# A change to a kernel

A Trainium2 kernel in Tile. Each change is traced through the code before it is run; then its result is given, and at the end why.

## The inputs

From the reference program:

~~~python
D_MODEL = 1024
BATCH = 1
SEQ = 512
DEPTH = 2
HEAD_DIM = 64
N_HEADS = D_MODEL // HEAD_DIM
N_HEADS_A = N_HEADS // 4
N_HEADS_B = N_HEADS // 4
N_HEADS_C = N_HEADS - N_HEADS_A - N_HEADS_B
WIDTH_A = N_HEADS_A * HEAD_DIM
WIDTH_B = N_HEADS_B * HEAD_DIM
WIDTH_C = N_HEADS_C * HEAD_DIM
DIFF_DIM = HEAD_DIM // 2
ROPE_THETA = 500000.0
ROPE_FRACTION = 4
Q_BLOCK = 128
MOBA_BLOCK = 256
MOBA_TOPK = 3
MOBA_Q_CHUNK = 32
DILATED_PATTERNS = ((128, 1), (512, 4), (2048, 16))
SW_BLOCK = 128
D_FF = ((8 * D_MODEL // 3 + 255) // 256) * 256
CONV_WIDTH = 3
EPS = 1e-6
NEG_INF = -1e30
kernel_name = 'hybrid_diff_moba_dilated_block'
_drawn_inputs = setup_inputs
def setup_inputs(seed: int = 0) -> dict:
    key = jax.random.key(seed)
    ks = jax.random.split(key, 16)
    nrm = jax.random.normal
    return {
        'x': nrm(ks[0], (BATCH, SEQ, D_MODEL), jnp.float32),
        'positions': jnp.broadcast_to(jnp.arange(SEQ, dtype=jnp.int32)[None, :], (BATCH, SEQ)),
        'g_mix': 1.0 + 0.02 * nrm(ks[1], (DEPTH, D_MODEL), jnp.float32),
        'w_in': nrm(ks[2], (DEPTH, D_MODEL, 3 * D_MODEL), jnp.float32) * D_MODEL ** -0.5,
        'w_out': nrm(ks[3], (DEPTH, D_MODEL, D_MODEL), jnp.float32) * D_MODEL ** -0.5,
        'lambda_q1': 0.1 * nrm(ks[4], (DEPTH, DIFF_DIM), jnp.float32),
        'lambda_k1': 0.1 * nrm(ks[5], (DEPTH, DIFF_DIM), jnp.float32),
        'lambda_q2': 0.1 * nrm(ks[6], (DEPTH, DIFF_DIM), jnp.float32),
        'lambda_k2': 0.1 * nrm(ks[7], (DEPTH, DIFF_DIM), jnp.float32),
        'g_diff': 1.0 + 0.02 * nrm(ks[8], (DEPTH, HEAD_DIM), jnp.float32),
        'g_ffn': 1.0 + 0.02 * nrm(ks[9], (DEPTH, D_MODEL), jnp.float32),
        'w_up': nrm(ks[10], (DEPTH, D_MODEL, 2 * D_FF), jnp.float32) * D_MODEL ** -0.5,
        'conv_w': nrm(ks[11], (DEPTH, CONV_WIDTH, 2 * D_FF), jnp.float32) * CONV_WIDTH ** -0.5,
        'conv_b': 0.01 * nrm(ks[12], (DEPTH, 2 * D_FF), jnp.float32),
        'w_down': nrm(ks[13], (DEPTH, D_FF, D_MODEL), jnp.float32) * D_FF ** -0.5,
        'g_final': 1.0 + 0.02 * nrm(ks[14], (D_MODEL,), jnp.float32),
    }
def setup_inputs(seed=0):
    import zlib
    import numpy as np
    out = dict(_drawn_inputs(seed))
    spreads = {}
    factors = {'g_mix': 2.684,
     'lambda_q2': 6.561,
     'g_diff': 4.505,
     'g_ffn': 2.777,
     'conv_b': 5.673,
     'g_final': 2.871}
    for name, (base, spread) in spreads.items():
        noise = np.random.default_rng([zlib.crc32(name.encode()), seed]).standard_normal(out[name].shape)
        drawn = base * np.exp(spread * noise) if base else spread * noise
        out[name] = __import__('jax').numpy.asarray(drawn.astype(out[name].dtype))
    for name, factor in factors.items():
        out[name] = (out[name] * factor).astype(out[name].dtype)
    return out
~~~

## The kernel

This version passes the check below. Parts that the changes do not touch are left out, as marked.

~~~python
import math
from collections import deque
from contextlib import ExitStack
import numpy as np
import concourse.bass as bass
import concourse.tile as tile
from concourse import mybir
from concourse._compat import with_exitstack
F = mybir.dt.float32
FR = mybir.dt.float32r
I32 = mybir.dt.int32
AF = mybir.ActivationFunctionType
OP = mybir.AluOpType
S, D, DEPTH, DFF = 512, 1024, 2, 2816
NT = S // 128
KD = D // 128
NF = DFF // 128
HALF = NF // 2
EPS = 1e-6
THETA = 500000.0
NEG = -1e30
SC64 = 64.0 ** -0.5
SC32 = 32.0 ** -0.5
MAGIC = 1.5 * 2.0 ** 23
PI_IN = 3.1415925
RAW_BUFS, HL_BUFS, PAGES, QUADS = 3, 4, 23, 10
def _two_pi_parts():
    c1 = 6.25
    c2 = 34.0 / 1024.0
    rest = 2.0 * math.pi - c1 - c2
    e = math.floor(math.log2(abs(rest)))
    c3 = round(rest * 2.0 ** (4 - e)) * 2.0 ** (e - 4)
    return c1, c2, c3, rest - c3
def _inv_freq(rot):
    half = rot // 2
    j = np.arange(half, dtype=np.float32) * np.float32(2.0) / np.float32(rot)
    return np.power(np.float32(THETA), -j).astype(np.float32)
# ... lines 38 to 48 left out
def kernel_body(
# ... lines 50 to 65 left out
    w_down: bass.AP,
    g_final: bass.AP,
    rope_c: bass.AP,
    out: bass.AP,
):
    nc = tc.nc
    V, A, G, T = nc.vector, nc.scalar, nc.gpsimd, nc.tensor
    const = ctx.enter_context(tc.tile_pool(name="const", bufs=1))
    sb = ctx.enter_context(tc.tile_pool(name="sb", bufs=1))
    pp = ctx.enter_context(tc.tile_pool(name="pp", bufs=1, space=bass.MemoryType.PSUM))
    ctx.enter_context(tc.manual_schedule())
    def page(name, dtype=F, shape=(128, 512)):
        return sb.tile(list(shape), dtype, name=name, tag="pg", bufs=PAGES)
    def quad(name, dtype=FR):
        return sb.tile([128, 4, 512], dtype, name=name, tag="quad", bufs=QUADS)
    def bank(name, dtype=F, shape=(128, 512)):
        return pp.tile(list(shape), dtype, name=name, tag="ps", bufs=8)
    def stat(name, n=8):
        return sb.tile([128, 8], F, name=name, tag="stat", bufs=24)[:, :n]
    units = []
    def add_tok(w, l, rows, pieces):
        for r in rows:
            units.append(("t", w, l, r, pieces))
    def add_feat(w, l, c0):
        units.append(("f", w, l, c0, None))
    KTILES = [(0, 2), (2, 2), (4, 2), (6, 2)]
    DOWN = [[(0, 2), (2, 2), (4, 2), (6, 2), (8, 2), (10, 1)],
# ... lines 93 to 117 left out
    def emit_dma():
        u = n_dma[0]
        if u >= len(units):
            return
        n_dma[0] += 1
        kind, w, l, a, pieces = units[u]
        if kind == "t":
            k0, n = a
            raw = sb.tile([128, 2, 512], F, name="raw", tag="raw", bufs=RAW_BUFS)
            o = 0
            for c0, nc_ in pieces:
                nc.sync.dma_start(
                    out=raw[:, 0:n, o:o + nc_],
                    in_=w[l, k0 * 128:(k0 + n) * 128, c0:c0 + nc_].rearrange("(k p) c -> p k c", p=128))
                o += nc_
        else:
            raw = sb.tile([128, KD, 128], F, name="raw", tag="raw", bufs=RAW_BUFS)
            nc.sync.dma_start(out=raw, in_=w[l, :, a:a + 128].rearrange("(k p) c -> p k c", p=128))
        raws[u] = raw
    def emit_split():
        u = n_split[0]
        if u >= len(units):
            return
        while n_dma[0] <= u:
            emit_dma()
        n_split[0] += 1
        raw = raws.pop(u)
        kind, _, _, a, _ = units[u]
        shape = [128, 2, 512] if kind == "t" else [128, KD, 128]
        hi = sb.tile(shape, FR, name="whi", tag="whi", bufs=HL_BUFS)
        lo = sb.tile(shape, FR, name="wlo", tag="wlo", bufs=HL_BUFS)
        n = a[1] if kind == "t" else KD
        A.copy(hi[:, 0:n], raw[:, 0:n])
        V.tensor_tensor(out=lo[:, 0:n], in0=raw[:, 0:n], in1=hi[:, 0:n], op=OP.subtract)
        his[u], los[u] = hi, lo
        emit_dma()
    def use(n=1, ahead=2):
        u0 = n_used[0]
        n_used[0] += n
        while n_split[0] < min(len(units), u0 + max(n, 1 + ahead)):
            emit_split()
        return [(his.pop(u), los.pop(u)) for u in range(u0, u0 + n)]
    now, credit, ratio = [0.0], [0.0], [0.0]
# ... lines 161 to 163 left out
        def __init__(self, cost, fn, deps=()):
            self.cost, self.fn, self.deps, self.done = cost, fn, deps, None
        def ready(self, force):
            for s, lat in self.deps:
                if s.done is None or (not force and now[0] < s.done + lat):
                    return False
            return True
    def push(kind, cost, fn, deps=()):
        s = Step(cost, fn, tuple(deps))
        queues[kind].append(s)
        return s
    def run_one(force=False):
        for f in ([False, True] if force else [False]):
            for q in queues.values():
# ... lines 178 to 184 left out
        return False
    def tick(us):
        now[0] += us
        credit[0] = min(credit[0] + us * ratio[0], 2.0)
        while credit[0] > 0 and run_one():
            pass
    def drain(step):
        while step.done is None:
            assert run_one(True)
    X = [[const.tile([128, 512], F, name=f"x{t}_{c}") for c in range(2)] for t in range(NT)]
    def load_x(t):
        for c in range(2):
            nc.sync.dma_start(out=X[t][c], in_=x[0, t * 128:(t + 1) * 128, c * 512:(c + 1) * 512])
    gbc = {}
    def load_g(key, src):
        g = [page("gbc") for _ in range(2)]
        for c in range(2):
            s = src[c * 512:(c + 1) * 512]
            nc.sync.dma_start(out=g[c], in_=bass.AP(tensor=s.tensor, offset=s.offset, ap=[[0, 128], [1, 512]]))
        gbc[key] = g
    load_x(0)
    load_g(("mix", 0), g_mix[0])
    emit_dma()
    load_x(1)
    emit_dma()
    load_x(2)
    emit_dma()
    load_x(3)
    emit_dma()
    jp = const.tile([128, 128], I32, name="jp")
    G.iota(jp, pattern=[[1, 128]], base=0, channel_multiplier=-1)
    ident = const.tile([128, 128], F, name="ident")
    V.tensor_scalar(out=ident, in0=jp, scalar1=0.0, scalar2=None, op0=OP.is_equal)
    identr = const.tile([128, 128], FR, name="identr")
    V.tensor_copy(identr, ident)
    eps_t = const.tile([128, 1], F, name="eps_t")
    V.memset(eps_t, EPS)
    halfpi = const.tile([128, 1], F, name="halfpi")
    V.memset(halfpi, math.pi / 2)
    c_pos_t = const.tile([128, NT], I32, name="c_pos_t")
    nc.gpsimd.dma_start(out=c_pos_t, in_=positions[0].rearrange("(t p) -> p t", p=128))
    ropec = const.tile([128, 4], F, name="ropec")
    nc.gpsimd.dma_start(out=ropec, in_=rope_c)
    lam_in = const.tile([128, 4, DEPTH * 32], F, name="lam_in")
    for i, s in enumerate((lambda_q1, lambda_k1, lambda_q2, lambda_k2)):
        nc.gpsimd.dma_start(out=lam_in[:, i, :],
                            in_=bass.AP(tensor=s.tensor, offset=s.offset, ap=[[0, 128], [1, DEPTH * 32]]))
    gd = const.tile([128, DEPTH], F, name="gd")
    for l in range(DEPTH):
        for h in range(2):
            nc.gpsimd.dma_start(out=gd[64 * h:64 * h + 64, l:l + 1],
                                in_=g_diff[l:l + 1, :].rearrange("a p -> p a"))
    CP = _two_pi_parts()
    def sincos(ang, k, r, sin, cos, sign):
        V.tensor_scalar(out=k, in0=ang, scalar1=1.0 / (2.0 * math.pi), scalar2=MAGIC, op0=OP.mult, op1=OP.add)
        V.tensor_scalar(out=k, in0=k, scalar1=MAGIC, scalar2=None, op0=OP.subtract)
        src = ang
        for c in CP:
            V.scalar_tensor_tensor(out=r, in0=k, scalar=-c, in1=src, op0=OP.mult, op1=OP.add)
            src = r
        V.tensor_scalar(out=r, in0=r, scalar1=PI_IN, scalar2=-PI_IN, op0=OP.min, op1=OP.max)
        A.activation(sin, r, AF.Sin, scale=sign)
        V.scalar_tensor_tensor(out=k, in0=r, scalar=-1.0, in1=r, op0=OP.mult, op1=OP.max)
        A.activation(cos, k, AF.Sin, scale=-1.0, bias=halfpi)
    cc_t = const.tile([128, NT, 8], F, name="cc_t")
    sn_t = const.tile([128, NT, 8], F, name="sn_t")
    def rope_tokens():
        inv = _inv_freq(8)
        pos = stat("pos_t", NT)
        V.tensor_copy(pos, c_pos_t)
        ang = const.tile([128, NT, 4], F, name="ang_t")
        k = const.tile([128, NT, 4], F, name="k_t")
        r = const.tile([128, NT, 4], F, name="r_t")
        for j in range(4):
            V.tensor_scalar(out=ang[:, :, j], in0=pos, scalar1=float(inv[j]), scalar2=None, op0=OP.mult)
        sincos(ang, k, r, sn_t[:, :, 4:8], cc_t[:, :, 0:4], 1.0)
        V.tensor_copy(cc_t[:, :, 4:8], cc_t[:, :, 0:4])
        V.tensor_scalar(out=sn_t[:, :, 0:4], in0=sn_t[:, :, 4:8], scalar1=-1.0, scalar2=None, op0=OP.mult)
    cos_f = const.tile([128, 512], F, name="cos_f")
    sin_f = const.tile([128, 512], F, name="sin_f")
    def rope_features():
        pi = page("pos_i", I32)
        s = positions[0]
        nc.gpsimd.dma_start(out=pi, in_=bass.AP(tensor=s.tensor, offset=s.offset, ap=[[0, 128], [1, 512]]))
        ang, k, r = page("ang"), page("k"), page("r")
        V.tensor_copy(k, pi)
        V.tensor_scalar(out=ang, in0=k, scalar1=ropec[:, 0:1], scalar2=None, op0=OP.mult)
        sincos(ang, k, r, sin_f, cos_f, ropec[:, 1:2])
        V.tensor_scalar(out=sin_f, in0=sin_f, scalar1=ropec[:, 2:3], scalar2=None, op0=OP.mult)
        V.tensor_scalar(out=cos_f, in0=cos_f, scalar1=ropec[:, 2:3], scalar2=ropec[:, 3:4],
                        op0=OP.mult, op1=OP.add)
    m_causal = const.tile([128, 512], F, name="m_causal")
    m_dilated = const.tile([128, 512], F, name="m_dilated")
    dist = page("dist", I32)
    G.iota(dist, pattern=[[-1, 512]], base=384, channel_multiplier=1)
    def causal_mask():
        V.tensor_scalar(out=m_causal, in0=dist, scalar1=0.0, scalar2=NEG, op0=OP.is_lt, op1=OP.mult)
    def dilated_mask():
        d, c, w = page("d", I32), page("c"), page("w")
        V.tensor_scalar(out=c, in0=dist, scalar1=128.0, scalar2=None, op0=OP.is_le)
        for m in (3, 15):
            V.tensor_scalar(out=d, in0=dist, scalar1=m, scalar2=None, op0=OP.bitwise_and)
            V.tensor_scalar(out=w, in0=d, scalar1=0.0, scalar2=None, op0=OP.is_equal)
            V.tensor_tensor(out=c, in0=c, in1=w, op=OP.add)
        V.tensor_scalar(out=w, in0=dist, scalar1=0.0, scalar2=None, op0=OP.is_ge)
        V.tensor_tensor(out=c, in0=c, in1=w, op=OP.mult)
        V.tensor_scalar(out=m_dilated, in0=c, scalar1=0.0, scalar2=NEG, op0=OP.is_equal, op1=OP.mult)
        for n in (2, 3):
            V.tensor_scalar(out=w, in0=c, scalar1=float(n), scalar2=math.log(n) / SC64,
                            op0=OP.is_equal, op1=OP.mult)
            V.tensor_tensor(out=m_dilated, in0=m_dilated, in1=w, op=OP.add)
    nlam = const.tile([128, DEPTH], F, name="nlam")
    def lambdas():
        e = stat("lam_e", 4)
        scr = page("lam_scr")
        for l in range(DEPTH):
            sl = slice(32 * l, 32 * l + 32)
            for i in range(2):
                V.tensor_tensor_reduce(out=scr[:, 0:32], in0=lam_in[:, 2 * i, sl], in1=lam_in[:, 2 * i + 1, sl],
                                       op0=OP.mult, op1=OP.add, scale=1.0, scalar=0.0,
                                       accum_out=e[:, 2 * l + i:2 * l + i + 1])
        A.activation(e, e, AF.Exp)
        for l in range(DEPTH):
            lam_init = 0.8 - 0.6 * math.exp(-0.3 * l)
            V.tensor_tensor(out=nlam[:, l:l + 1], in0=e[:, 2 * l + 1:2 * l + 2], in1=e[:, 2 * l:2 * l + 1],
                            op=OP.subtract)
            V.tensor_scalar(out=nlam[:, l:l + 1], in0=nlam[:, l:l + 1], scalar1=-lam_init, scalar2=None, op0=OP.add)
            V.tensor_scalar(out=gd[:, l:l + 1], in0=gd[:, l:l + 1], scalar1=1.0 - lam_init, scalar2=None, op0=OP.mult)
    bones = const.tile([128, 128], F, name="bones")
# ... lines 314 to 316 left out
    convs = {}
    def load_conv(l):
        n = 2 * NF
        r1 = page("cv1", F, (128, 128))
        r2 = page("cv2", F, (128, 128))
        cw = conv_w[l].rearrange("w (f p) -> (w f) p", p=128)
        cb = conv_b[l].rearrange("(f p) -> f p", p=128)
        nc.gpsimd.dma_start(out=r1, in_=cw[0:128, :])
        nc.gpsimd.dma_start(out=r2[0:3 * n - 128, :], in_=cw[128:3 * n, :])
        nc.gpsimd.dma_start(out=r2[3 * n - 128:4 * n - 128, :], in_=cb)
        convs[l] = (r1, r2)
    def make_conv(l):
        r1, r2 = convs[l]
        m = 8 * NF - 128
        b = bank("cvp")
        T.transpose(b[:, 0:128], r1, ident)
        T.transpose(b[:, 128:128 + m], r2[0:m, :], ident[0:m, 0:m])
        t = sb.tile([128, 8 * NF], F, name="conv", tag="conv", bufs=1)
        A.copy(t, b[:, 0:8 * NF])
        convs[l] = t
    ssum = {}
    def square(t, c):
        if t not in ssum:
            ssum[t] = stat("ss", 2)
        scr = page("sqs")
        A.activation(scr, X[t][c], AF.Square, accum_out=ssum[t][:, c:c + 1])
    def rstd_of(t):
        ss = ssum.pop(t)
        r = stat("rstd", 4)
        V.tensor_scalar(out=r[:, 0:1], in0=ss[:, 0:1], scalar1=ss[:, 1:2], scalar2=1.0 / D, op0=OP.add, op1=OP.mult)
        A.activation(r[:, 1:2], r[:, 0:1], AF.Ln, bias=eps_t)
        A.activation(r[:, 1:2], r[:, 1:2], AF.Exp, scale=-0.5)
        y = r[:, 1:2]
        V.scalar_tensor_tensor(out=r[:, 2:3], in0=r[:, 0:1], scalar=EPS, in1=y, op0=OP.add, op1=OP.mult)
        V.tensor_scalar(out=r[:, 2:3], in0=r[:, 2:3], scalar1=y, scalar2=-0.5, op0=OP.mult, op1=OP.mult)
        V.tensor_scalar(out=r[:, 3:4], in0=r[:, 2:3], scalar1=1.5, scalar2=y, op0=OP.add, op1=OP.mult)
        return r[:, 3:4]
    hn = {}
    def norm(t, key):
        r = rstd_of(t)
        hn[t] = [page("hn") for _ in range(2)]
        for c in range(2):
            V.scalar_tensor_tensor(out=hn[t][c], in0=X[t][c], scalar=r, in1=gbc[key][c], op0=OP.mult, op1=OP.mult)
    hT = {}
    def new_hT():
        hT["hi"] = [quad("hTh") for _ in range(2)]
        hT["lo"] = [quad("hTl") for _ in range(2)]
    def hT_of(t):
        h = hn.pop(t)
        for c in range(2):
            b = bank("htp", F, (128, 4, 128))
            for k in range(4):
                T.transpose(b[:, k, :], h[c][:, 128 * k:128 * k + 128], ident)
            hi = hT["hi"][c][:, :, 128 * t:128 * t + 128]
            lo = hT["lo"][c][:, :, 128 * t:128 * t + 128]
            A.copy(hi, b)
            V.tensor_tensor(out=lo, in0=b, in1=hi, op=OP.subtract)
        now[0] += 0.9
    def three(o, ah, al, bh, bl, first, last):
        T.matmul(o, lhsT=ah, rhs=bh, start=first, stop=False)
        T.matmul(o, lhsT=ah, rhs=bl, start=False, stop=False)
        T.matmul(o, lhsT=al, rhs=bh, start=False, stop=last)
    def tok_mm(o, act, t, wts, ks, first, last):
        n = sum(len(k) for k in ks)
        i = 0
        for (wh, wl), kk in zip(wts, ks):
            for j, k in enumerate(kk):
                ah, al = act(k)
                sl = slice(128 * t, 128 * t + 128)
                three(o, ah[:, sl], al[:, sl], wh[:, j, :], wl[:, j, :], first and i == 0, last and i == n - 1)
                i += 1
        return n * 0.65
    def act_h(k):
        return hT["hi"][k // 4][:, k % 4, :], hT["lo"][k // 4][:, k % 4, :]
    def tok_group(name, evac, joint_first=False, hooks=None):
        banks = [bank(name) for _ in range(NT)]
        if joint_first:
            wts = use(4, 0)
            for t in range(NT):
                if hooks:
                    hooks(t)
                us = tok_mm(banks[t], act_h, t, wts, [(0, 1), (2, 3), (4, 5), (6, 7)], True, True)
                evac(t, banks[t])
                tick(us)
            return
        for i in range(4):
            wts = use()
            for t in range(NT):
                us = tok_mm(banks[t], act_h, t, wts, [(2 * i, 2 * i + 1)], i == 0, i == 3)
                if i == 3:
                    evac(t, banks[t])
                tick(us)
    def feat_group(name, halves=None):
        b = bank(name)
        (wh, wl), = use()
        for k in range(KD):
            ah, al = act_h(k)
            three_f(b, wh[:, k, :], wl[:, k, :], ah, al, k == 0, k == KD - 1)
            if k % 2:
                tick(1.3)
        return b
    def three_f(o, wh, wl, ah, al, first, last):
        T.matmul(o, lhsT=wh, rhs=ah, start=first, stop=False)
        T.matmul(o, lhsT=wh, rhs=al, start=False, stop=False)
        T.matmul(o, lhsT=wl, rhs=ah, start=False, stop=last)
    def add_x(t, c, b):
        V.tensor_tensor(out=X[t][c], in0=b, in1=X[t][c], op=OP.add)
    att = {}
    def start_attention(l):
        att.clear()
        att.update(l=l, last_v={}, fin={}, order=[])
    def qk_rope_tokens(t, b):
# ... lines 429 to 435 left out
        V.tensor_tensor(out=r[:, :, 0:4], in0=yv[:, :, 4:8], in1=sn_t[:, t, None, 0:4].to_broadcast([128, 16, 4]),
                        op=OP.mult)
        V.tensor_tensor(out=r[:, :, 4:8], in0=yv[:, :, 0:4], in1=sn_t[:, t, None, 4:8].to_broadcast([128, 16, 4]),
                        op=OP.mult)
        V.tensor_tensor(out=yv[:, :, 0:8], in0=yv[:, :, 0:8], in1=cc, op=OP.mult)
        V.tensor_tensor(out=yv[:, :, 0:8], in0=yv[:, :, 0:8], in1=r, op=OP.add)
        tiles = []
        for qk in range(2):
            w = sb.tile([128, 8, 128], FR, name="qkst", tag="qkst", bufs=2)
# ... lines 445 to 462 left out
    def rope_feature(b, name):
        sh, y = page("sh"), page("yf")
        V.stream_shuffle(out=sh, in_=b, mask=[(i + 8) % 16 if i < 16 else i for i in range(32)])
        V.tensor_tensor(out=y, in0=b, in1=cos_f, op=OP.mult)
        G.tensor_tensor(out=sh, in0=sh, in1=sin_f, op=OP.mult)
        V.tensor_tensor(out=y, in0=y, in1=sh, op=OP.add)
        hi, lo = page(name + "h", FR), page(name + "l", FR)
        A.copy(hi, y)
        V.tensor_tensor(out=lo, in0=y, in1=hi, op=OP.subtract)
        return hi, lo
    def softmax(ps, dst, i, mask, sc, acc):
        n = 128 * (i + 1)
        V.tensor_tensor_reduce(out=dst, in0=ps, in1=mask[:, 512 - n:512], op0=OP.add, op1=OP.min,
                               scale=-sc, scalar=3e38, accum_out=acc[0])
        A.activation(dst, dst, AF.Exp, scale=-1.0, bias=acc[0], accum_out=acc[1])
    def p_views(x3, x20, x1):
        return {3: x3, 2: x20[:, 0:384], 0: x20[:, 384:512], 1: x1}
    def add_pair(kind, pr, mixq, slot, vsrc, qk=None, mask=None, vdep=()):
        st = {}
        l = att["l"]
        order = att["order"]
        def score(i):
# ... lines 485 to 544 left out
        def value(j):
            if j == 0:
                st["o"] = bank("pv")
            for h in range(2):
                T.matmul(st["o"][64 * h:64 * h + 64, 128 * j:512], lhsT=vsrc(j, h), rhs=st["pt"][h, j],
                         start=j == 0, stop=j == NT - 1)
# ... lines 551 to 557 left out
        def finish_diff0():
            sq = page("osq")
            A.activation(sq, st["o"], AF.Square)
            st["sq"] = sq
        def finish_diff1():
            o = st["o"]
            if slot == 0:
                att[mixq] = (quad("mixh"), quad("mixl"))
            mh, ml = att[mixq]
            v = bank("ov")
            T.matmul(v, lhsT=bones, rhs=st["sq"], start=True, stop=True)
            y, a = st["sq"], page("oa")
            A.activation(y, v, AF.Ln, bias=eps_t)
            A.activation(y, y, AF.Exp, scale=-0.5)
            V.scalar_tensor_tensor(out=a, in0=v, scalar=EPS, in1=y, op0=OP.add, op1=OP.mult)
            V.tensor_tensor(out=a, in0=a, in1=y, op=OP.mult)
            V.tensor_scalar(out=a, in0=a, scalar1=-0.5, scalar2=1.5, op0=OP.mult, op1=OP.add)
            V.tensor_tensor(out=a, in0=a, in1=y, op=OP.mult)
            V.scalar_tensor_tensor(out=a, in0=o, scalar=gd[:, l:l + 1], in1=a, op0=OP.mult, op1=OP.mult)
            A.copy(mh[:, slot, :], a)
            V.tensor_tensor(out=ml[:, slot, :], in0=a, in1=mh[:, slot, :], op=OP.subtract)
# ... lines 579 to 607 left out
    def mixer(l, first):
        start_attention(l)
        last = {}
        def ev_qk(t, b):
            if t:
                last["e"]()
                now[0] += 1.0
            last["e"] = qk_rope_tokens(t, b)
        def pre(t):
            if first:
                hT_of(t)
                if t + 2 < NT and t + 2 in ssum:
                    pass
        ratio[0] = 0.0
        tok_group("qka", ev_qk, True, norm_hooks[0])
        e = push("E", 1.0, last["e"])
        e.cost, now[0] = 1.0, now[0]
        att["avail"] = [(e, 1.5)]
        ratio[0] = 0.5
        vab = quad("vab", F)
        vc = quad("vc", F)
        got_v = Step(0.0, None)
        for pr in range(2):
            add_pair("A", pr, "mixab", pr, lambda j, h, pr=pr: vab[:, j, 128 * pr + 64 * h:128 * pr + 64 * h + 64],
                     vdep=[(got_v, 1.5)])
        att["avail"] = []
        for f in later:
            f()
        later.clear()
        tok_group("vab", lambda t, b: A.copy(vab[:, t, :], b))
        got_v.done = now[0]
        tok_group("vc", lambda t, b: A.copy(vc[:, t, :], b))
        ratio[0] = 0.7
        for p in range(6):
# ... lines 642 to 645 left out
            if p < 2:
                add_pair("B", p, "mixab", 2 + p,
                         lambda j, h, p=p: vab[:, j, 256 + 128 * p + 64 * h:256 + 128 * p + 64 * h + 64],
                         q + k, m_causal)
            else:
                add_pair("C", p - 2, "mixc", p - 2,
                         lambda j, h, p=p: vc[:, j, 128 * (p - 2) + 64 * h:128 * (p - 2) + 64 * h + 64],
                         q + k, m_dilated)
        load_g(("ffn", l), g_ffn[l])
        def act_m(k):
            mh, ml = att["mixab" if k < 4 else "mixc"]
            return mh[:, k % 4, :], ml[:, k % 4, :]
        for k in range(4):
            drain(att["fin"]["mixab", k])
        for c in range(2):
            banks = [bank("op") for _ in range(NT)]
            for i in range(2):
                wts = use()
                for t in range(NT):
                    us = tok_mm(banks[t], act_m, t, wts, [(2 * i, 2 * i + 1)], i == 0, i == 1)
                    if i == 1:
                        add_x(t, c, banks[t])
                    tick(us)
        for k in range(2):
            drain(att["fin"]["mixc", k])
        for c in range(2):
            banks = [bank("op") for _ in range(NT)]
            wts = use()
            for t in range(NT):
                us = tok_mm(banks[t], act_m, t, wts, [(4, 5)], True, True)
                add_x(t, c, banks[t])
                tick(us)
        for k in range(2, 4):
            drain(att["fin"]["mixc", k])
        wts = use(2)
        new_hT()
        for t in range(NT):
            for c in range(2):
                b = bank("op")
                us = tok_mm(b, act_m, t, wts[c:c + 1], [(6, 7)], True, True)
                add_x(t, c, b)
                square(t, c)
                now[0] += us
            norm(t, ("ffn", l))
            if t >= 2:
                hT_of(t - 2)
    def mlp(l, nxt):
        cv = convs[l]
        keep = {}
        def conv(b, f, name):
            u = page(name)
            A.activation(u, b, AF.Identity, scale=cv[:, 88 + f:89 + f], bias=cv[:, 132 + f:133 + f])
            V.scalar_tensor_tensor(out=u[:, 1:512], in0=b[:, 0:511], scalar=cv[:, 44 + f:45 + f], in1=u[:, 1:512],
                                   op0=OP.mult, op1=OP.add)
            V.scalar_tensor_tensor(out=u[:, 2:512], in0=b[:, 0:510], scalar=cv[:, f:f + 1], in1=u[:, 2:512],
                                   op0=OP.mult, op1=OP.add)
            return u
        for h in range(2):
            gh = [quad("gh") for _ in range(3)]
            gl = [quad("gl") for _ in range(3)]
            for p in range(HALF):
                f = HALF * h + p
                if h == 0 and p == 0:
                    wts = use(2, 2)
                    bs = [bank("up") for _ in range(2)]
                    for s in range(2):
                        for g in range(2):
                            wh, wl = wts[g]
                            for k in range(KD):
                                ah, al = act_h(k)
                                sl = slice(256 * s, 256 * s + 256)
                                three_f(bs[g][:, sl], wh[:, k, :], wl[:, k, :], ah[:, sl], al[:, sl],
                                        k == 0, k == KD - 1)
                            now[0] += 2.6
                            if s == 0:
                                hT_of(2 + g)
                    bg, bv = bs
                else:
                    bg = feat_group("upg")
                    bv = feat_group("upv")
                cg = conv(bg, f, "cg")
                A.activation(cg, cg, AF.Silu)
                cvl = conv(bv, NF + f, "cv")
                V.tensor_tensor(out=cvl, in0=cg, in1=cvl, op=OP.mult)
                A.copy(gh[p // 4][:, p % 4, :], cvl)
                V.tensor_tensor(out=gl[p // 4][:, p % 4, :], in0=cvl, in1=gh[p // 4][:, p % 4, :], op=OP.subtract)
            def act_g(k):
                return gh[k // 4][:, k % 4, :], gl[k // 4][:, k % 4, :]
            for c in range(2):
                banks = [bank("dn") for _ in range(NT)]
                rows = DOWN[c]
                end = h == 1 and c == 1
                m = len(rows) - 2 if end else len(rows)
                for i in range(m):
                    wts = use()
                    k0, n = rows[i]
                    for t in range(NT):
                        us = tok_mm(banks[t], act_g, t, wts, [tuple(range(k0, k0 + n))], i == 0, i == len(rows) - 1)
                        if i == len(rows) - 1:
                            add_x(t, c, banks[t])
                            if h == 1:
                                square(t, c)
                        now[0] += us
                if end:
                    wts = use(2)
                    ks = [tuple(range(k0, k0 + n)) for k0, n in rows[m:]]
                    if nxt is not None:
                        new_hT()
                    for t in range(NT):
                        us = tok_mm(banks[t], act_g, t, wts, ks, False, True)
                        add_x(t, c, banks[t])
                        square(t, c)
                        now[0] += us
                        if nxt is not None:
                            norm(t, nxt)
                            if t >= 2:
                                hT_of(t - 2)
                        else:
                            final(t)
                elif h == 1 and c == 0:
                    if nxt is not None:
                        load_g(nxt, g_mix[l + 1])
                    else:
                        load_g("final", g_final)
    def final(t):
        r = rstd_of(t)
        for c in range(2):
            o = page("o")
            V.scalar_tensor_tensor(out=o, in0=X[t][c], scalar=r, in1=gbc["final"][c], op0=OP.mult, op1=OP.mult)
            nc.sync.dma_start(out=out[0, t * 128:(t + 1) * 128, c * 512:(c + 1) * 512], in_=o)
    def hooks_first(t):
        hT_of(t)
    def hooks_next(t):
        if t in (1, 2):
            hT_of(t + 1)
    norm_hooks = [hooks_first]
    new_hT()
    for t in range(NT):
        for c in range(2):
            square(t, c)
        norm(t, ("mix", 0))
    rope_tokens()
    lambdas()
    causal_mask()
    later = [rope_features, dilated_mask]
    for l in range(DEPTH):
        load_conv(l)
        mixer(l, l == 0)
        make_conv(l)
        mlp(l, ("mix", l + 1) if l + 1 < DEPTH else None)
        norm_hooks[0] = hooks_next
_INS = ["x", "positions", "g_mix", "w_in", "w_out", "lambda_q1", "lambda_k1", "lambda_q2", "lambda_k2",
        "g_diff", "g_ffn", "w_up", "conv_w", "conv_b", "w_down", "g_final"]
def build(arrays):
    import concourse.bacc as bacc
    nc = bacc.Bacc("TRN2", target_bir_lowering=False, num_devices=1)
    args = [nc.dram_tensor(n, a.shape, mybir.dt.from_np(a.dtype), kind="ExternalInput").ap()
            for n, a in arrays.items()]
    args.append(nc.dram_tensor("out_0_dram", (1, S, D), F, kind="ExternalOutput").ap())
    with tile.TileContext(nc) as tc:
        kernel_body(tc, *args)
    return nc
def kernel(**inputs):
    from concourse.bass_utils import run_bass_kernel_spmd
    arrays = {f"in_{n}_dram": np.ascontiguousarray(inputs[n]) for n in _INS}
    arrays["in_rope_c_dram"] = _rope_consts()
    nc = build(arrays)
    r = run_bass_kernel_spmd(nc, [arrays], core_ids=[0])
    return r.results[0]["out_0_dram"]
~~~

## The check

Each version is built for the chip and then run in the instruction-level simulator with its race detector on. The run must end, and the outputs must be finite and agree with the reference within bounds. A version can fail by a data race, a semaphore race, a deadlock, NaN or inf, wrong values, a read of memory that it has not written, or a refusal by the build. The simulator fills memory that was never written with NaN and refuses most reads of bytes that still belong to an earlier tile. Tile gives a tile its slot at its first write; tiles of one tag take their slots in the order in which the code first writes them, while other ready work may be reordered; a deadlock over slots is found when the kernel is built.

## Change 1, to the kernel above

~~~diff
--- before.py
+++ after.py
@@ -23,7 +23,8 @@
 SC32 = 32.0 ** -0.5
 MAGIC = 1.5 * 2.0 ** 23
 PI_IN = 3.1415925
-RAW_BUFS, HL_BUFS, PAGES, QUADS = 3, 4, 23, 10
+RAW_BUFS, HL_BUFS, PAGES, NORM_PAGES, QUADS, SIDE_BANKS = 3, 4, 16, 7, 10, 4
+PRIO = 300
 def _two_pi_parts():
     c1 = 6.25
     c2 = 34.0 / 1024.0
@@ -69,19 +70,54 @@
     out: bass.AP,
 ):
     nc = tc.nc
-    V, A, G, T = nc.vector, nc.scalar, nc.gpsimd, nc.tensor
+    in_order = [False]
+    class Ordered:
+        def __init__(self, engine):
+            self.engine = engine
+        def __getattr__(self, name):
+            f = getattr(self.engine, name)
+            def call(*a, **k):
+                i = f(*a, **k)
+                if in_order[0]:
+                    tc.keep_in_program_order(i)
+                return i
+            return call
+    V, A, G, T = Ordered(nc.vector), Ordered(nc.scalar), Ordered(nc.gpsimd), Ordered(nc.tensor)
     const = ctx.enter_context(tc.tile_pool(name="const", bufs=1))
     sb = ctx.enter_context(tc.tile_pool(name="sb", bufs=1))
     pp = ctx.enter_context(tc.tile_pool(name="pp", bufs=1, space=bass.MemoryType.PSUM))
-    ctx.enter_context(tc.manual_schedule())
+    NORM = {"gbc", "hn", "o", "ya", "ra", "sh", "yf"}
     def page(name, dtype=F, shape=(128, 512)):
-        return sb.tile(list(shape), dtype, name=name, tag="pg", bufs=PAGES)
+        norm = name in NORM
+        return sb.tile(list(shape), dtype, name=name, tag="pg" if norm else "ap",
+                       bufs=NORM_PAGES if norm else PAGES)
     def quad(name, dtype=FR):
         return sb.tile([128, 4, 512], dtype, name=name, tag="quad", bufs=QUADS)
+    SIDE = {"sc", "ptp", "pv", "ov", "stk", "htp", "cvp", "upv"}
     def bank(name, dtype=F, shape=(128, 512)):
-        return pp.tile(list(shape), dtype, name=name, tag="ps", bufs=8)
+        side = name in SIDE
+        return pp.tile(list(shape), dtype, name=name, tag="side" if side else "main",
+                       bufs=SIDE_BANKS if side else 8 - SIDE_BANKS)
     def stat(name, n=8):
         return sb.tile([128, 8], F, name=name, tag="stat", bufs=24)[:, :n]
+    tables = {"load": None, "ops": []}
+    def behind(ins, prev):
+        tc.add_manual_dep(ins.ins, prev.ins.name,
+                          mybir.DependencyInfo(mybir.DependencyClass.NoSync, mybir.DependencyReason.DATA),
+                          reason="one table set at a time")
+    def table_set(name):
+        p = A.preload_act_table_set(name)
+        for i in tables["ops"]:
+            behind(p, i)
+        if tables["load"] is not None:
+            behind(p, tables["load"])
+        tables.update(load=p, ops=[])
+    def act(out, in_, func, **kw):
+        i = A.activation(out, in_, func, **kw)
+        behind(i, tables["load"])
+        tables["ops"].append(i)
+    LN_EXP = "natural_log_exp_and_others"
+    SILU = "silu_and_others"
     units = []
     def add_tok(w, l, rows, pieces):
         for r in rows:
@@ -147,8 +183,9 @@
         hi = sb.tile(shape, FR, name="whi", tag="whi", bufs=HL_BUFS)
         lo = sb.tile(shape, FR, name="wlo", tag="wlo", bufs=HL_BUFS)
         n = a[1] if kind == "t" else KD
-        A.copy(hi[:, 0:n], raw[:, 0:n])
-        V.tensor_tensor(out=lo[:, 0:n], in0=raw[:, 0:n], in1=hi[:, 0:n], op=OP.subtract)
+        with tc.high_priority(PRIO if u > 3 else 0):
+            A.copy(hi[:, 0:n], raw[:, 0:n])
+            V.tensor_tensor(out=lo[:, 0:n], in0=raw[:, 0:n], in1=hi[:, 0:n], op=OP.subtract)
         his[u], los[u] = hi, lo
         emit_dma()
     def use(n=1, ahead=2):
@@ -202,15 +239,15 @@
             s = src[c * 512:(c + 1) * 512]
             nc.sync.dma_start(out=g[c], in_=bass.AP(tensor=s.tensor, offset=s.offset, ap=[[0, 128], [1, 512]]))
         gbc[key] = g
+    c_pos_t = const.tile([128, NT], I32, name="c_pos_t")
+    nc.gpsimd.dma_start(out=c_pos_t, in_=positions[0].rearrange("(t p) -> p t", p=128))
     load_x(0)
+    emit_dma()
     load_g(("mix", 0), g_mix[0])
-    emit_dma()
-    load_x(1)
-    emit_dma()
-    load_x(2)
-    emit_dma()
-    load_x(3)
-    emit_dma()
+    for t in range(1, NT):
+        load_x(t)
+        if t < RAW_BUFS:
+            emit_dma()
     jp = const.tile([128, 128], I32, name="jp")
     G.iota(jp, pattern=[[1, 128]], base=0, channel_multiplier=-1)
     ident = const.tile([128, 128], F, name="ident")
@@ -221,8 +258,6 @@
     V.memset(eps_t, EPS)
     halfpi = const.tile([128, 1], F, name="halfpi")
     V.memset(halfpi, math.pi / 2)
-    c_pos_t = const.tile([128, NT], I32, name="c_pos_t")
-    nc.gpsimd.dma_start(out=c_pos_t, in_=positions[0].rearrange("(t p) -> p t", p=128))
     ropec = const.tile([128, 4], F, name="ropec")
     nc.gpsimd.dma_start(out=ropec, in_=rope_c)
     lam_in = const.tile([128, 4, DEPTH * 32], F, name="lam_in")
@@ -243,9 +278,9 @@
             V.scalar_tensor_tensor(out=r, in0=k, scalar=-c, in1=src, op0=OP.mult, op1=OP.add)
             src = r
         V.tensor_scalar(out=r, in0=r, scalar1=PI_IN, scalar2=-PI_IN, op0=OP.min, op1=OP.max)
-        A.activation(sin, r, AF.Sin, scale=sign)
+        act(sin, r, AF.Sin, scale=sign)
         V.scalar_tensor_tensor(out=k, in0=r, scalar=-1.0, in1=r, op0=OP.mult, op1=OP.max)
-        A.activation(cos, k, AF.Sin, scale=-1.0, bias=halfpi)
+        act(cos, k, AF.Sin, scale=-1.0, bias=halfpi)
     cc_t = const.tile([128, NT, 8], F, name="cc_t")
     sn_t = const.tile([128, NT, 8], F, name="sn_t")
     def rope_tokens():
@@ -303,7 +338,7 @@
                 V.tensor_tensor_reduce(out=scr[:, 0:32], in0=lam_in[:, 2 * i, sl], in1=lam_in[:, 2 * i + 1, sl],
                                        op0=OP.mult, op1=OP.add, scale=1.0, scalar=0.0,
                                        accum_out=e[:, 2 * l + i:2 * l + i + 1])
-        A.activation(e, e, AF.Exp)
+        act(e, e, AF.Exp)
         for l in range(DEPTH):
             lam_init = 0.8 - 0.6 * math.exp(-0.3 * l)
             V.tensor_tensor(out=nlam[:, l:l + 1], in0=e[:, 2 * l + 1:2 * l + 2], in1=e[:, 2 * l:2 * l + 1],
@@ -317,8 +352,7 @@
     convs = {}
     def load_conv(l):
         n = 2 * NF
-        r1 = page("cv1", F, (128, 128))
-        r2 = page("cv2", F, (128, 128))
+        r1, r2 = (page("cvr", F, (128, 128)) for _ in range(2))
         cw = conv_w[l].rearrange("w (f p) -> (w f) p", p=128)
         cb = conv_b[l].rearrange("(f p) -> f p", p=128)
         nc.gpsimd.dma_start(out=r1, in_=cw[0:128, :])
@@ -334,27 +368,26 @@
         t = sb.tile([128, 8 * NF], F, name="conv", tag="conv", bufs=1)
         A.copy(t, b[:, 0:8 * NF])
         convs[l] = t
-    ssum = {}
+    ssum, hn = {}, {}
     def square(t, c):
         if t not in ssum:
             ssum[t] = stat("ss", 2)
-        scr = page("sqs")
-        A.activation(scr, X[t][c], AF.Square, accum_out=ssum[t][:, c:c + 1])
+            hn[t] = []
+        hn[t].append(page("hn"))
+        A.activation(hn[t][c], X[t][c], AF.Square, accum_out=ssum[t][:, c:c + 1])
     def rstd_of(t):
         ss = ssum.pop(t)
         r = stat("rstd", 4)
         V.tensor_scalar(out=r[:, 0:1], in0=ss[:, 0:1], scalar1=ss[:, 1:2], scalar2=1.0 / D, op0=OP.add, op1=OP.mult)
-        A.activation(r[:, 1:2], r[:, 0:1], AF.Ln, bias=eps_t)
-        A.activation(r[:, 1:2], r[:, 1:2], AF.Exp, scale=-0.5)
+        act(r[:, 1:2], r[:, 0:1], AF.Ln, bias=eps_t)
+        act(r[:, 1:2], r[:, 1:2], AF.Exp, scale=-0.5)
         y = r[:, 1:2]
         V.scalar_tensor_tensor(out=r[:, 2:3], in0=r[:, 0:1], scalar=EPS, in1=y, op0=OP.add, op1=OP.mult)
         V.tensor_scalar(out=r[:, 2:3], in0=r[:, 2:3], scalar1=y, scalar2=-0.5, op0=OP.mult, op1=OP.mult)
         V.tensor_scalar(out=r[:, 3:4], in0=r[:, 2:3], scalar1=1.5, scalar2=y, op0=OP.add, op1=OP.mult)
         return r[:, 3:4]
-    hn = {}
     def norm(t, key):
         r = rstd_of(t)
-        hn[t] = [page("hn") for _ in range(2)]
         for c in range(2):
             V.scalar_tensor_tensor(out=hn[t][c], in0=X[t][c], scalar=r, in1=gbc[key][c], op0=OP.mult, op1=OP.mult)
     hT = {}
@@ -395,7 +428,11 @@
             for t in range(NT):
                 if hooks:
                     hooks(t)
-                us = tok_mm(banks[t], act_h, t, wts, [(0, 1), (2, 3), (4, 5), (6, 7)], True, True)
+                us = 0.0
+                for i in range(4):
+                    us += tok_mm(banks[t], act_h, t, wts[i:i + 1], [(2 * i, 2 * i + 1)], i == 0, i == 3)
+                    if t == NT - 1 and i < 3:
+                        emit_split()
                 evac(t, banks[t])
                 tick(us)
             return
@@ -474,7 +511,7 @@
         n = 128 * (i + 1)
         V.tensor_tensor_reduce(out=dst, in0=ps, in1=mask[:, 512 - n:512], op0=OP.add, op1=OP.min,
                                scale=-sc, scalar=3e38, accum_out=acc[0])
-        A.activation(dst, dst, AF.Exp, scale=-1.0, bias=acc[0], accum_out=acc[1])
+        act(dst, dst, AF.Exp, scale=-1.0, bias=acc[0], accum_out=acc[1])
     def p_views(x3, x20, x1):
         return {3: x3, 2: x20[:, 0:384], 0: x20[:, 384:512], 1: x1}
     def add_pair(kind, pr, mixq, slot, vsrc, qk=None, mask=None, vdep=()):
@@ -567,8 +604,8 @@
             v = bank("ov")
             T.matmul(v, lhsT=bones, rhs=st["sq"], start=True, stop=True)
             y, a = st["sq"], page("oa")
-            A.activation(y, v, AF.Ln, bias=eps_t)
-            A.activation(y, y, AF.Exp, scale=-0.5)
+            act(y, v, AF.Ln, bias=eps_t)
+            act(y, y, AF.Exp, scale=-0.5)
             V.scalar_tensor_tensor(out=a, in0=v, scalar=EPS, in1=y, op0=OP.add, op1=OP.mult)
             V.tensor_tensor(out=a, in0=a, in1=y, op=OP.mult)
             V.tensor_scalar(out=a, in0=a, scalar1=-0.5, scalar2=1.5, op0=OP.mult, op1=OP.add)
@@ -613,27 +650,32 @@
                 last["e"]()
                 now[0] += 1.0
             last["e"] = qk_rope_tokens(t, b)
-        def pre(t):
-            if first:
-                hT_of(t)
-                if t + 2 < NT and t + 2 in ssum:
-                    pass
         ratio[0] = 0.0
-        tok_group("qka", ev_qk, True, norm_hooks[0])
+        if first:
+            in_order[0] = True
+            first_group(ev_qk)
+            lambdas()
+            causal_mask()
+            in_order[0] = False
+            table_set(SILU)
+            rope_features()
+            table_set(LN_EXP)
+            dilated_mask()
+        else:
+            tok_group("qka", ev_qk, True, hooks_next)
         e = push("E", 1.0, last["e"])
         e.cost, now[0] = 1.0, now[0]
         att["avail"] = [(e, 1.5)]
         ratio[0] = 0.5
         vab = quad("vab", F)
         vc = quad("vc", F)
+        for v in (vab, vc):
+            G.memset(v[:, 0, 0:1], 0.0)
         got_v = Step(0.0, None)
         for pr in range(2):
             add_pair("A", pr, "mixab", pr, lambda j, h, pr=pr: vab[:, j, 128 * pr + 64 * h:128 * pr + 64 * h + 64],
                      vdep=[(got_v, 1.5)])
         att["avail"] = []
-        for f in later:
-            f()
-        later.clear()
         tok_group("vab", lambda t, b: A.copy(vab[:, t, :], b))
         got_v.done = now[0]
         tok_group("vc", lambda t, b: A.copy(vc[:, t, :], b))
@@ -652,6 +694,7 @@
                          lambda j, h, p=p: vc[:, j, 128 * (p - 2) + 64 * h:128 * (p - 2) + 64 * h + 64],
                          q + k, m_dilated)
         load_g(("ffn", l), g_ffn[l])
+        load_conv(l)
         def act_m(k):
             mh, ml = att["mixab" if k < 4 else "mixc"]
             return mh[:, k % 4, :], ml[:, k % 4, :]
@@ -668,27 +711,27 @@
                     tick(us)
         for k in range(2):
             drain(att["fin"]["mixc", k])
-        for c in range(2):
-            banks = [bank("op") for _ in range(NT)]
-            wts = use()
-            for t in range(NT):
-                us = tok_mm(banks[t], act_m, t, wts, [(4, 5)], True, True)
-                add_x(t, c, banks[t])
-                tick(us)
-        for k in range(2, 4):
-            drain(att["fin"]["mixc", k])
         wts = use(2)
         new_hT()
-        for t in range(NT):
-            for c in range(2):
-                b = bank("op")
-                us = tok_mm(b, act_m, t, wts[c:c + 1], [(6, 7)], True, True)
-                add_x(t, c, b)
-                square(t, c)
-                now[0] += us
-            norm(t, ("ffn", l))
-            if t >= 2:
-                hT_of(t - 2)
+        for t0 in (0, 2):
+            banks = {(t, c): bank("op") for t in (t0, t0 + 1) for c in range(2)}
+            for t in (t0, t0 + 1):
+                for c in range(2):
+                    us = tok_mm(banks[t, c], act_m, t, wts[c:c + 1], [(4, 5)], True, False)
+                    tick(us)
+            if t0 == 0:
+                for k in range(2, 4):
+                    drain(att["fin"]["mixc", k])
+                wts += use(2, 0)
+            for t in (t0, t0 + 1):
+                for c in range(2):
+                    us = tok_mm(banks[t, c], act_m, t, wts[2 + c:3 + c], [(6, 7)], False, True)
+                    add_x(t, c, banks[t, c])
+                    square(t, c)
+                    now[0] += us
+                norm(t, ("ffn", l))
+                if t >= 2:
+                    hT_of(t - 2)
     def mlp(l, nxt):
         cv = convs[l]
         keep = {}
@@ -706,25 +749,29 @@
             for p in range(HALF):
                 f = HALF * h + p
                 if h == 0 and p == 0:
-                    wts = use(2, 2)
-                    bs = [bank("up") for _ in range(2)]
-                    for s in range(2):
-                        for g in range(2):
+                    wts = use(4, 0)
+                    bs = [bank("up") for _ in range(4)]
+                    for i in range(2):
+                        for g in range(4):
                             wh, wl = wts[g]
                             for k in range(KD):
                                 ah, al = act_h(k)
-                                sl = slice(256 * s, 256 * s + 256)
+                                sl = slice(256 * i, 256 * i + 256)
                                 three_f(bs[g][:, sl], wh[:, k, :], wl[:, k, :], ah[:, sl], al[:, sl],
                                         k == 0, k == KD - 1)
                             now[0] += 2.6
-                            if s == 0:
-                                hT_of(2 + g)
-                    bg, bv = bs
+                            if i == 0 and g in (1, 3):
+                                hT_of(2 + g // 2)
+                            if i == 1:
+                                emit_split()
+                    table_set(SILU)
+                if h == 0 and p < 2:
+                    bg, bv = bs[2 * p:2 * p + 2]
                 else:
                     bg = feat_group("upg")
                     bv = feat_group("upv")
                 cg = conv(bg, f, "cg")
-                A.activation(cg, cg, AF.Silu)
+                act(cg, cg, AF.Silu)
                 cvl = conv(bv, NF + f, "cv")
                 V.tensor_tensor(out=cvl, in0=cg, in1=cvl, op=OP.mult)
                 A.copy(gh[p // 4][:, p % 4, :], cvl)
@@ -735,7 +782,7 @@
                 banks = [bank("dn") for _ in range(NT)]
                 rows = DOWN[c]
                 end = h == 1 and c == 1
-                m = len(rows) - 2 if end else len(rows)
+                m = len(rows) - 3 if end else len(rows)
                 for i in range(m):
                     wts = use()
                     k0, n = rows[i]
@@ -747,7 +794,7 @@
                                 square(t, c)
                         now[0] += us
                 if end:
-                    wts = use(2)
+                    wts = use(3)
                     ks = [tuple(range(k0, k0 + n)) for k0, n in rows[m:]]
                     if nxt is not None:
                         new_hT()
@@ -763,6 +810,7 @@
                         else:
                             final(t)
                 elif h == 1 and c == 0:
+                    table_set(LN_EXP)
                     if nxt is not None:
                         load_g(nxt, g_mix[l + 1])
                     else:
@@ -770,30 +818,48 @@
     def final(t):
         r = rstd_of(t)
         for c in range(2):
-            o = page("o")
+            o = hn[t][c]
             V.scalar_tensor_tensor(out=o, in0=X[t][c], scalar=r, in1=gbc["final"][c], op0=OP.mult, op1=OP.mult)
             nc.sync.dma_start(out=out[0, t * 128:(t + 1) * 128, c * 512:(c + 1) * 512], in_=o)
-    def hooks_first(t):
-        hT_of(t)
     def hooks_next(t):
-        if t in (1, 2):
-            hT_of(t + 1)
-    norm_hooks = [hooks_first]
+        if t == 2:
+            hT_of(3)
+    table_set(LN_EXP)
     new_hT()
-    for t in range(NT):
-        for c in range(2):
-            square(t, c)
-        norm(t, ("mix", 0))
-    rope_tokens()
-    lambdas()
-    causal_mask()
-    later = [rope_features, dilated_mask]
+    first_banks = [bank("qka") for _ in range(NT)]
+    def first_group(evac):
+        wts = {}
+        def mm(t, i):
+            us = tok_mm(first_banks[t], act_h, t, wts[i], [(2 * i, 2 * i + 1)], i == 0, i == 3)
+            if i == 3:
+                evac(t, first_banks[t])
+            now[0] += us
+        def squares(n):
+            for c in range(2):
+                square(n, c)
+        squares(0)
+        norm(0, ("mix", 0))
+        for n in range(NT):
+            if n + 1 < NT:
+                squares(n + 1)
+            wts[n] = use(1, 0)
+            hT_of(n)
+            if n + 1 < NT:
+                norm(n + 1, ("mix", 0))
+            else:
+                table_set(SILU)
+                rope_tokens()
+                table_set(LN_EXP)
+            for i in range(n):
+                mm(n, i)
+                if n == NT - 1:
+                    emit_split()
+            for t in range(n + 1):
+                mm(t, n)
     for l in range(DEPTH):
-        load_conv(l)
         mixer(l, l == 0)
         make_conv(l)
         mlp(l, ("mix", l + 1) if l + 1 < DEPTH else None)
-        norm_hooks[0] = hooks_next
 _INS = ["x", "positions", "g_mix", "w_in", "w_out", "lambda_q1", "lambda_k1", "lambda_q2", "lambda_k2",
         "g_diff", "g_ffn", "w_up", "conv_w", "conv_b", "w_down", "g_final"]
 def build(arrays):
~~~

### Trace

1. The diff, hunk by hunk.
- Constants: `PAGES` 23 becomes 16 plus `NORM_PAGES` 7; `SIDE_BANKS` 4.
- `Ordered` wraps the four engines; `manual_schedule` goes; `page` splits into tags `ap`/`pg`, `bank` into `side`/`main`.
- `table_set`/`act` chain activation-table loads by NoSync edges.
- `emit_split` gets a priority; the opening DMAs are reordered.
- `load_conv` uses one name `cvr`, called later; `square` writes its scratch into `hn[t]`.
- `tok_group` joint form: loop over i, early `emit_split`.
- `mixer`: `first_group` for layer 0, `hooks_next` for layer 1, memsets on `vab`/`vc`, output projection merged into pairs of tokens.
- `mlp`: four first groups together, three joint last rows, `table_set` calls.
- `final` reuses `hn`; `hooks_next` changes; `first_group` is new.

2. Opening and weight slots. `emit_dma()` runs once before `load_g`, then for t=1,2, so 3 raws fill `RAW_BUFS` = 3. In `first_group`, `use(1, 0)` splits unit n at trip n: four hi/lo pairs for `HL_BUFS` = 4. At n=3, `mm(3, 0)` is the last reader of `wts[0]`, and only then does `emit_split()` ask for a fifth pair. The same holds for i=1,2. No later work is needed for the slot, so this closes.

3. `first_group` order of accumulation. n=0: mm(0,0). n=1: mm(1,0), mm(0,1), mm(1,1). n=2: mm(2,0), mm(2,1), then column 2 for t=0..2. n=3: mm(3,0..2), then column 3 for t=0..3 with evac. Each token sees i=0,1,2,3 with start only at 0 and stop at 3, and each bank is whole. `hT_of(n)` is called before any mm on token n, so all four token slices of `hT` are written in layer 0.

4. `pg` slots in `first_group`. `gbc` 2, `hn[0]` 2, `hn[1]` 2 make 6. `squares(2)` at n=1 needs 8 in all: one is free, and `hn[0]` was last read by `hT_of(0)` at n=0, earlier in the code. `squares(3)` likewise follows `hT_of(1)`. In-order keeping cannot hold this up.

5. Does `square` writing into `hn[t][c]` spoil anything? The Square result is junk, then `norm` overwrites the full 128x512 tile from `X`. `final` likewise overwrites it before the DMA. The elementwise output is never read as a square, so the merge is harmless.

6. `pg` slots at the end of `mlp`. With h=1, c=0, `square(t, 0)` makes four pages, then `gbc` two: 6. `square(0, 1)` takes the seventh. `square(1, 1)` needs an eighth, which `hn[0]` supplies once `hT_of(0)` has transposed it. That call stands later in the code (trip t=2), but it depends only on `norm(0)`, the two `side` banks and new `hT` quads, none of which wait for `square(1, 1)`. `manual_schedule` is gone and `in_order` is False there, so ready work can go ahead. In the last layer `final(0)` releases both pages by its DMA. No cycle is found.

7. `quad` slots at that point: `gh`/`gl` of h=1 are 6, new `hT` 4, total 10 = `QUADS`; the old `hT` ended with the up groups. In `mixer`, of the quads whose lines are printed, `hT` 4, `vab`, `vc`, two `mixab`, two `mixc` make 10 as well. The memsets on `v[:, 0, 0:1]` only take the slots early; `A.copy(vab[:, t, :], b)` covers every element afterwards.

8. The merged output projection. `use(2)` gives the (4,5) weights for c=0,1, `use(2, 0)` the (6,7) ones: four pairs, unit order as before. The banks get `True, False` and then `False, True`, one chain each. Four `op` banks are the four `main` banks; the drained steps that are printed use `pv` and `ov`, which are `side`. `hT_of(0)` and `hT_of(1)` are called at t=2,3.

9. Who converts tokens 2 and 3 for the FFN? In `mlp`, `if i == 0 and g in (1, 3): hT_of(2 + g // 2)` gives 2 + 0 = 2 and 2 + 1 = 3, both before i=1 reads columns 256..511. All four slices are written. The i=1 start in the same bank comes after the i=0 group has stopped; as the Trainium skill's PSUM page says, a start clears bits and not data, so the finished half keeps its sums.

10. Who converts tokens 2 and 3 for layer 1's attention? At the end of `mlp(0, ...)`, unchanged lines say `norm(t, nxt)` and `if t >= 2: hT_of(t - 2)`: t=2 gives `hT_of(0)`, t=3 gives `hT_of(1)`. The rest is left to the hook. The old one was `if t in (1, 2): hT_of(t + 1)`, that is 2 and 3. The new one is `if t == 2: hT_of(3)`.

11. Running layer 1's `tok_group("qka", ev_qk, True, hooks_next)`: t=0, hook does nothing, reads columns 0..127 (written). t=1, hook does nothing, reads 128..255 (written). t=2, hook calls `hT_of(3)`, which writes 384..511; then `tok_mm(banks[2], act_h, 2, ...)` reads `ah[:, 256:384]` and `al[:, 256:384]`. No call has written those columns of these tiles.

12. Could another line call `hT_of(2)`? The printed calls are in `first_group` (layer 0 only), the output projection (0 and 1, for the FFN), `mlp` p=0 (2 and 3, for the FFN, into the earlier `hT`) and the hook. `new_hT()` at the end of `mlp` made four fresh quads for layer 1. A hidden call before this point would, in the passing code, have popped `hn[2]` ahead of the hook's own `hn.pop(2)` and raised a KeyError, and no hunk adds one. So the gap is certain. `hn[2]` is normalised and then dropped.

13. What do the bytes hold? These quads take slots of the `quad` tag that earlier tiles, among them the old `hT`, have used. All ten slots were in use in layer 0. Columns 256..383 of each of the four planes, in all four tiles, therefore still belong to an earlier tile when the stationary load reads them. The `vab`, `vc` and feature groups read the same columns later.

14. Remaining places. `use(3)` with three joint rows holds three of four pairs and m = len - 3 still starts each bank at i=0, since 11 k-tiles in pieces of at most 2 give six rows or more. The table edges run forward in code on the scalar engine. Whether the set behind `SILU` holds Sin, the Trainium skill does not say. Parts of `add_pair`, `score` and `qk_rope_tokens` are left out, so their `ap` and `side` counts cannot be formed.

15. Weighing. No slot cycle is met in the printed lines. The missing `hT_of(2)` is on every schedule, in layer 1's first projection, ahead of any comparison of outputs: the simulator is expected to refuse the read of columns 256..383, bytes this tile never wrote. Wrong values or NaN would only be the later form of the same fault.

Verdict before the run: it reads memory that it has not written, or goes out of bounds (chance of passing: 3 in 100).

### Result

The version read memory that it had not written, or went out of bounds.

~~~text
RuntimeError: Attempt to read data for sbuf tensor hTh_5189 (id: 669) accessed memory that's potentially conflicting with
  - hTl_2522 (line 95, id: 372)
~~~

## Trying a fix

Step 11 found it, and step 13 the stale bytes. The tile read, `hTh_5189` (id 669), fits layer 1's high quad; `hTl_2522` (line 95, id 372) is the earlier low quad whose bytes still fill the columns that the missing `hT_of(2)` should have written.

~~~diff
--- before.py
+++ after.py
@@ -823,6 +823,6 @@
             nc.sync.dma_start(out=out[0, t * 128:(t + 1) * 128, c * 512:(c + 1) * 512], in_=o)
     def hooks_next(t):
-        if t == 2:
-            hT_of(3)
+        if t in (1, 2):
+            hT_of(t + 1)
     table_set(LN_EXP)
     new_hT()
~~~

Columns 256..383 are now written at the hook of t=1, before token 2's matmuls. `hn[2]` now holds its `pg` pages until those transposes: with `hn[3]` that is four of seven once `gbc` is released, and `hT_of(2)` needs only `norm(2)` and two `side` banks. The remaining risk is a second fault in layer 1 that the refused read hid, or a slot cycle in left-out lines. Chance of passing: 86 in 100.

The patched version passed the check.

The patched version passed; it was not run on a chip. The patch cures the fault: token 2's slice is written before it is read. It gives up only the new hook's condition and keeps the rest of the change. Calling `hT_of(2)` after the token loop at the end of `mlp` could also mend it; that was not run. The forecast's "needs only" omits `ident` and the new quads' slots.

## Why change 1 failed

The check's rule decides the case: most reads of bytes that still belong to an earlier tile are refused, and a matmul's read of its stationary operand, as here, is among them. Before the change, the old hook's calls at t = 1 and 2 wrote the last two slices of the new quads in time. A chip would be harmed too (not run): by the code, the matmul would use an earlier tile's bytes as the activations of tokens 256 to 383 in layer 1.

The trace in hindsight. The forecast before the first run was right. Steps 10 and 11 decided it, and step 12 excluded a hidden call. Step 12's list of the printed calls is incomplete: it leaves out those at the end of `mlp`, which step 10 gives. They make only slices 0 and 1 of layer 1's quads, so the gap remains. Step 6's "depends only on" omits `ident`, which is written long before and adds no wait on `square(1, 1)`. Step 13's earlier owner is confirmed by the message; that it was the FFN's `hT` is likely, not stated. The refused read came in the simulator, so the build had finished: that bears out step 6, which met no `pg` cycle, and settles step 14's unseen `ap` and `side` counts as far as deadlock goes. The patched version's pass extends both to the longer hold on `hn[2]`, and shows that the refused read hid no second fault that this check can find. Whether the set behind `SILU` holds Sin, which step 14 left open, is not shown by the pass alone.

To carry over. When a change removes, moves or makes conditional a call that writes one slice of a shared tile, list every remaining producer call per slice and layer, and check that each slice that is read is written in the newly made tile before its first read.
